# A change to a kernel

A Trainium2 kernel in Tile for eight cores. Each change is traced through the code before it is run; then its result is given, and at the end why.

## The inputs

From the reference program:

~~~python
D_MODEL = 1024
BATCH = 1
SEQ = 256
DEPTH = 2
N_MIXERS = 2
ALPHA = (2 * DEPTH) ** 0.25
BETA = (8 * DEPTH) ** -0.25
LN_EPS = 1e-5
D_FF = 2816
GM_WIDTH = 3 * D_MODEL
GM_CHUNK = 128
GM_GROUPS = 16
GM_GCH = GM_WIDTH // GM_GROUPS
HEAD_DIM = 64
N_HEADS = D_MODEL // HEAD_DIM
N_KV = 4
HPG = N_HEADS // N_KV
CMP_BLOCK = 32
CMP_STRIDE = 16
CMP_HIDDEN = 256
SLC_BLOCK = 64
SLC_TOP = 16
WINDOW = 512
Q_BLOCK = 128
ROPE_THETA = 10000.0
NEG = -1e30
NSA_COLS = N_HEADS * HEAD_DIM + 6 * N_KV * HEAD_DIM + 3 * N_HEADS
kernel_name = 'hybrid_gmlp_nsa_macaron_deepnorm'
_first_inputs = setup_float32
_narrow_inputs = setup_float32
_drawn_inputs = setup_float32
def setup_float32(seed: int = 0) -> dict:
    key = jax.random.key(0)
    kx, k0, k1 = jax.random.split(key, 3)
    out = {'x': jax.random.normal(kx, (BATCH, SEQ, D_MODEL), jnp.float32)}
    out.update(_layer(k0, 'l0_', 0))
    out.update(_layer(k1, 'l1_', 1))
    return out
def setup_float32(seed=0):
    import zlib
    import numpy as np
    out = dict(_first_inputs(seed))
    spreads = {}
    factors = {'l0_ln1_g': 5.372,
     'l0_ln1_b': 5.1,
     'l0_gm_ln_g': 8.0,
     'l0_gm_ln_b': 8.0,
     'l0_ln2_g': 5.856,
     'l0_ln2_b': 5.371,
     'l0_ln3_g': 5.567,
     'l0_ln3_b': 5.403,
     'l1_ln1_g': 5.599,
     'l1_ln1_b': 5.219,
     'l1_nsa_cmp_pe_k': 8.0,
     'l1_nsa_cmp_w1_k': 2.751,
     'l1_nsa_cmp_pe_v': 19.074,
     'l1_ln2_g': 28.674,
     'l1_ln2_b': 27.176,
     'l1_ln3_g': 31.964,
     'l1_ln3_b': 30.361}
    for name, (base, spread) in spreads.items():
        noise = np.random.default_rng([zlib.crc32(name.encode()), seed]).standard_normal(out[name].shape)
        drawn = base * np.exp(spread * noise) if base else spread * noise
        out[name] = __import__('jax').numpy.asarray(drawn.astype(out[name].dtype))
    for name, factor in factors.items():
        out[name] = (out[name] * factor).astype(out[name].dtype)
    return out
def setup_float32(seed=0):
    out = dict(_narrow_inputs(seed))
    wider = {'l1_ln2_g': 4.68, 'l1_ln2_b': 4.68, 'l1_ln3_g': 6.34, 'l1_ln3_b': 6.35}
    for name, times in wider.items():
        mean = out[name].mean()
        out[name] = (mean + times * (out[name] - mean)).astype(out[name].dtype)
    return out
def setup_float32(seed=0):
    import zlib
    import numpy as np
    out = dict(_drawn_inputs(seed))
    spreads = {}
    factors = {}
    for name, (base, spread) in spreads.items():
        noise = np.random.default_rng([zlib.crc32(name.encode()), seed]).standard_normal(out[name].shape)
        drawn = base * np.exp(spread * noise) if base else spread * noise
        out[name] = __import__('jax').numpy.asarray(drawn.astype(out[name].dtype))
    for name, factor in factors.items():
        out[name] = (out[name] * factor).astype(out[name].dtype)
    return out
def setup_inputs():
    return {k: jnp.asarray(v).astype(jnp.bfloat16) for k, v in setup_float32(0).items()}
~~~

## The kernel

This version passes the check below.

~~~python
import math
import ml_dtypes
import numpy as np
import concourse.bass as bass
from concourse import mybir
BF = mybir.dt.bfloat16
FH = mybir.dt.float16
F32 = mybir.dt.float32
ACT = mybir.ActivationFunctionType
ALU = mybir.AluOpType
AX = mybir.AxisListType
ENG = mybir.EngineType
GROUPS = [list(range(8))]
ALPHA = 4.0 ** 0.25
EPS = 1e-5
NSUB = 6
CORES = ("core_a", "core_b", "hbm")
def input_shard_spec():
    spec = {}
    for l in (0, 1):
        for f in (1, 2):
            spec[f"l{l}_ffn{f}_w_out"] = (CORES, None)
    spec["l0_gm_ln_g"] = (CORES,)
    spec["l0_gm_ln_b"] = (CORES,)
    spec["l0_gm_w_s"] = (CORES, None, None)
    spec["l0_gm_b_s"] = (CORES, None)
    spec["l0_gm_w_out"] = (CORES, None)
    spec["l1_nsa_w_out"] = (CORES, None)
    return spec
def _consts():
    p = np.arange(128)
    eye = np.eye(128, dtype=np.float32)
    causal = np.where(p[None, :] <= p[:, None], 0.0, -1e30).astype(np.float32)
    n = np.arange(16)
    cm = []
    for x in (0, 1):
        t = 128 * x + p
        ok = (16 * n + 31)[None, :] <= t[:, None]
        ok &= (n < 15)[None, :]
        cm.append(np.tile(np.where(ok, 0.0, -1e30).astype(np.float32), (1, 2)))
    tril = (p[None, :] <= p[:, None]).astype(np.float32)
    cb = np.concatenate([causal, causal, cm[0], cm[1], tril], axis=1)
    ce = np.concatenate([eye, 0.5 * eye], axis=1)
    bm = ((p[:, None] // 8) == (p[None, :] // 8)).astype(np.float32) / 8.0
    cs = np.concatenate([bm, np.zeros((128, 1)), np.full((128, 1), EPS), np.full((128, 1), -0.5)], axis=1)
    freq = (10000.0 ** (-np.arange(32, dtype=np.float32) / np.float32(32))).astype(np.float32)
    cols = []
    for x in (0, 1):
        ang = (128 * x + p).astype(np.float32)[:, None] * freq[None, :]
        c, s = np.cos(ang), np.sin(ang)
        c64 = np.concatenate([c, c], axis=1)
        s64 = np.concatenate([-s, s], axis=1)
        cols.append(np.concatenate([0.125 * c64, 0.125 * c64, c64, c64], axis=1))
        cols.append(np.concatenate([0.125 * s64, 0.125 * s64, s64, s64], axis=1))
    angc = (16 * n + 31).astype(np.float32)[None, :] * freq[p % 32][:, None]
    cols += [np.cos(angc), np.sin(angc)]
    cols.append((p >= 31).astype(np.float32)[:, None])
    cf = np.concatenate(cols, axis=1).astype(np.float32)
    return ce.astype(ml_dtypes.bfloat16), cb.astype(ml_dtypes.bfloat16), cs.astype(np.float32), cf
NEED = {0: 0, 1: 7, 2: 13, 3: 19, 4: 33, 5: 39}
PACE = {("R", 0, 0): 2, ("R", 0, 1): 2, ("G", 0, 0): 3, ("G", 0, 1): 1}
for _i in (2, 3, 4, 5):
    for _X in (0, 1):
        PACE["R", _i, _X] = 3
FFN_AT = {-1: 1, 2: 1, 3: 1, 7: 1}
AT = {1: {-1: 1, 2: 1, 4: 1, 5: 1}, 2: FFN_AT, 3: FFN_AT, 4: {-1: 1, 0: 1, 1: 1, 2: 1}, 5: FFN_AT}
class Kern:
    def __init__(self, tc, ins, outs):
        self.tc, self.nc, self.ins, self.out = tc, tc.nc, ins, outs[0]
    def mm(self, out, lhsT, rhs, start, stop):
        return self.nc.tensor.matmul(out, lhsT, rhs, start=start, stop=stop)
    def ps(self, shape, dt=F32, tag="mm"):
        return self.psum[tag].tile(shape, dt, name=tag, tag=tag)
    def wk(self, shape, dt, tag):
        pool = self.work1 if tag in ("ra", "rb", "hx", "hq", "pexp", "pb", "pT", "pc", "gsq", "gz", "gwr", "part0", "part1", "gv0", "gv1", "gu0", "gu1") else self.work
        return pool.tile(shape, dt, name=tag, tag=tag)
    def load(self, out, in_):
        d = self.nc.sync.dma_start(out=out, in_=in_)
        if self.gate is not None:
            info = mybir.DependencyInfo(mybir.DependencyClass.Sync, mybir.DependencyReason.DATA)
            self.tc.add_manual_dep(d.ins, self.gate.ins.name, info, reason="paced load")
    def release(self, n, gate):
        self.gate = gate
        for _ in range(min(n, len(self.loads))):
            self.loads.pop(0)()
        self.gate = None
    def ffn_chunks(self, l, f):
        ins, pid = self.ins, self.pid
        src = ins[f"l{l}_ffn{f}_w_in"].rearrange("(a p) f -> p a f", p=128)
        s2 = ins[f"l{l}_ffn{f}_w_out"]
        def win(a, q):
            def go():
                if (a, q) == (0, 0):
                    self.w[f"ffn{l}{f}"] = (self.fw.tile([128, 8, 2, 352], BF, name="wi", tag="wi"),
                                            self.fw.tile([128, 3, 1024], BF, name="wo", tag="wo"))
                wi = self.w[f"ffn{l}{f}"][0]
                self.load(wi[:, a:a + 4, q, :], src[:, a:a + 4, bass.ds(pid * 352 + 2816 * q, 352)])
            return go
        def wo2():
            wo = self.w[f"ffn{l}{f}"][1]
            self.load(wo[:, 0:2, :], s2[0:256, :].rearrange("(a p) f -> p a f", p=128))
            self.load(wo[0:96, 2, :], s2[256:352, :])
        return [win(0, 0), win(0, 1), win(4, 0), win(4, 1), wo2]
    def gm_chunks(self):
        ins, pp, pid = self.ins, self.pers, self.pid
        wv = pp.tile([128, 8, 384], BF, name="gwv")
        wu = pp.tile([128, 8, 384], BF, name="gwu")
        wgo = pp.tile([96, 4, 1024], BF, name="gwo")
        ws = pp.tile([128, 2, 128], BF, name="gws")
        gG = pp.tile([128, 384], BF, name="gG")
        gB = pp.tile([128, 384], BF, name="gB")
        bsr = pp.tile([128, 2, 128], BF, name="bsr")
        self.nc.gpsimd.memset(bsr[:], 0.0)
        src = ins["l0_gm_w_in"].rearrange("(a p) f -> p a f", p=128)
        self.w["gm"] = (wv, wu, wgo, ws, gG, gB, bsr)
        def small():
            self.load(self.cb[:], self.cbd[:, :])
            self.load(ws[:], ins["l0_gm_w_s"].rearrange("g t s -> t g s"))
            self.load(gG[:], ins["l0_gm_ln_g"][:].partition_broadcast(128))
            self.load(gB[:], ins["l0_gm_ln_b"][:].partition_broadcast(128))
            self.load(bsr[0:1, :, :], ins["l0_gm_b_s"][:, :].unsqueeze(0))
        def win(w, a, off):
            return lambda: self.load(w[:, a:a + 4, :], src[:, a:a + 4, bass.ds(pid * 384 + off, 384)])
        return [win(wv, 0, 3072), win(wv, 4, 3072), win(wu, 0, 0), win(wu, 4, 0), small,
                lambda: self.load(wgo[:], ins["l0_gm_w_out"].rearrange("(a p) f -> p a f", p=96))]
    def nsa_chunks(self):
        ins, pp, pid = self.ins, self.pers, self.pid
        wn = pp.tile([128, 8, 648], BF, name="wn")
        src = ins["l1_nsa_w_in"].rearrange("(a p) f -> p a f", p=128)
        grp = pid // 2
        w1 = pp.tile([128, 2, 16, 256], BF, name="w1")
        w2 = pp.tile([128, 2, 2, 64], BF, name="w2")
        pe = pp.tile([16, 2, 128], BF, name="pe")
        wno = pp.tile([128, 1024], BF, name="wno")
        self.w["nsa"] = (wn, w1, w2, pe, wno)
        def q():
            self.load(wn[:, :, 0:128], src[:, :, bass.ds(pid * 128, 128)])
            self.load(wn[:, :, 384:390], src[:, :, bass.ds(pid * 6 + 2560, 6)])
        def kv(j, c0):
            return lambda: self.load(wn[:, :, c0:c0 + 64], src[:, :, bass.ds(grp * 64 + 1024 + 256 * j, 64)])
        def small():
            for k, c in enumerate("kv"):
                self.load(pe[:, k, :], ins[f"l1_nsa_cmp_pe_{c}"].rearrange("(j l) d -> j (l d)", l=2))
                self.load(w2[:, k], ins[f"l1_nsa_cmp_w2_{c}"].rearrange("(b p) d -> p b d", p=128))
        def cw(k, h):
            s1 = ins[f"l1_nsa_cmp_w1_{'kv'[k]}"].rearrange("(j l) d h -> (l d) j h", l=2)
            return lambda: self.load(w1[:, k, h:h + 8, :], s1[:, h:h + 8, :])
        return [small] + [cw(k, h) for k in (0, 1) for h in (0, 8)] + [q] + \
            [kv(j, c0) for j, c0 in ((0, 392), (1, 520), (2, 128), (4, 192), (3, 256), (5, 320))] + \
            [lambda: self.load(self.cf[:], self.cfd[:, :]), lambda: self.load(wno[:], ins["l1_nsa_w_out"][:, :])]
    def lnp_chunk(self, i):
        def go():
            l, k = i // 3, i % 3 + 1
            for j, w in enumerate(("g", "b")):
                src = self.ins[f"l{l}_ln{k}_{w}"].rearrange("(g c) -> g c", c=128)
                src = src.unsqueeze(0).broadcast_to([16, 8, 128])
                self.load(self.lnp[:, 2 * i + j, :], src)
        return go
    def setup(self):
        nc, ins, pp = self.nc, self.ins, self.pers
        self.pid = nc.sync.partition_id()
        self.gate = None
        self.w = {}
        ce_np, cb_np, cs_np, cf_np = _consts()
        ced = nc.inline_tensor(ce_np, name="kce")
        csd = nc.inline_tensor(cs_np, name="kcs")
        self.cbd = nc.inline_tensor(cb_np, name="kcb")
        self.cfd = nc.inline_tensor(cf_np, name="kcf")
        ce = pp.tile([128, ce_np.shape[1]], BF, name="ce")
        cs = pp.tile([128, cs_np.shape[1]], F32, name="cs")
        self.cb = pp.tile([128, cb_np.shape[1]], BF, name="cb")
        self.cf = pp.tile([128, cf_np.shape[1]], F32, name="cf")
        self.lnp = pp.tile([128, 12, 128], BF, name="lnp")
        xt = pp.tile([128, 2, 1024], BF, name="xt")
        xres = pp.tile([128, 2, 128], BF, name="xres")
        x = ins["x"]
        nc.scalar.preload_act_table(ACT.Silu)
        nc.scalar.dma_start(out=ce[:], in_=ced[:, :])
        f01 = self.ffn_chunks(0, 1)
        nc.sync.dma_start(out=xt[:, 0, :], in_=x[0, 0:128, :])
        f01[0]()
        f01[1]()
        nc.sync.dma_start(out=xt[:, 1, :], in_=x[0, 128:256, :])
        f01[2]()
        f01[3]()
        f01[4]()
        for X in (0, 1):
            nc.scalar.dma_start(
                out=xres[:, X, :],
                in_=x[0][bass.ds(nc.scalar.partition_id() * 16 + 128 * X, 16), :].rearrange("t (g c) -> (t g) c", c=128))
        nc.scalar.dma_start(out=cs[:], in_=csd[:, :])
        self.lnp_chunk(0)()
        self.loads = self.gm_chunks()
        self.loads.insert(5, self.lnp_chunk(1))
        f02 = self.ffn_chunks(0, 2)
        self.loads += f02 + [self.lnp_chunk(2)] + self.ffn_chunks(1, 1) + [self.lnp_chunk(3)] + self.nsa_chunks() + \
            [self.lnp_chunk(4)] + self.ffn_chunks(1, 2) + [self.lnp_chunk(5)]
        self.nload = len(self.loads)
        self.ident = ce[:, 0:128]
        self.halfI = ce[:, 128:256]
        self.identh = pp.tile([128, 128], FH, name="identh")
        self.causal2 = self.cb[:, 0:256].rearrange("p (h s) -> p h s", h=2)
        self.cmask = [self.cb[:, 256 + 32 * X:288 + 32 * X].rearrange("p (h n) -> p h n", h=2) for X in (0, 1)]
        self.tril = self.cb[:, 320:448]
        self.bm = cs[:, 0:128]
        self.epsc = cs[:, 128:130]
        self.mhalf = cs[:, 130:131]
        self.cos = [self.cf[:, 512 * X:256 + 512 * X] for X in (0, 1)]
        self.sin = [self.cf[:, 256 + 512 * X:512 + 512 * X] for X in (0, 1)]
        self.cosc = self.cf[:, 1024:1040]
        self.sinc = self.cf[:, 1040:1056]
        self.anym = self.cf[:, 1056:1057]
        warm = pp.tile([128, 512], BF, name="warm")
        nc.vector.memset(warm[:], 0.0)
        self.warm = warm
        self.heat(10)
        nc.vector.tensor_copy(self.identh[:], self.ident)
        self.xt, self.xres = xt, xres
        self.x0T = pp.tile([128, 2, 8, 128], BF, name="x0T")
        self.res = [None, None]
    def heat(self, n):
        wp = self.ps([128, 512])
        for _ in range(n):
            self.mm(wp[:], self.warm[:, 0:128], self.warm[:], True, True)
    def xT0(self, X):
        nc = self.nc
        tp = self.ps([128, 8, 128], BF, "s")
        for g in range(8):
            nc.tensor.transpose(tp[:, g, :], self.xt[:, X, g * 128:(g + 1) * 128], self.ident)
        nc.vector.tensor_copy(self.x0T[:, X, 0:4, :], tp[:, 0:4, :])
        nc.scalar.copy(self.x0T[:, X, 4:8, :], tp[:, 4:8, :])
    def split_residual(self, xf, X):
        nc = self.nc
        hi = self.wk([128, 128], BF, f"rhi{X}")
        lo = self.wk([128, 128], BF, f"rlo{X}")
        nc.scalar.mul(hi[:], xf, ALPHA)
        nc.vector.scalar_tensor_tensor(lo[:], xf, ALPHA, hi[:], ALU.mult, ALU.subtract)
        self.res[X] = (hi, lo)
    def xs(self, i, X, g):
        if i == 0:
            return self.x0T[:, X, g, :]
        if i in (1, 4):
            return self.ag[i - 1][X][:].rearrange("p r (t g) -> p (r t) g", g=8)[:, :, g]
        return self.ag[i - 1][X][:, :, g * 16:(g + 1) * 16]
    def bcast(self, dst, src, **kw):
        sem = self.sems[self.nsem]
        self.nsem += 1
        n = self.cc.remote_dma_broadcast_einops(dst, src, remote_sem=sem, **kw)
        self.cc.wait_inc(sem, n, acquire=[dst])
    def rsdt(self, i):
        return FH if i < 5 else BF
    def rsv(self, i, X):
        ap = self.rs[i][X][:]
        return ap if i < 5 else ap.bitcast(BF)
    def out_proj(self, i, X, terms):
        nc = self.nc
        part = self.wk([128, 1024], self.rsdt(i), f"part{X}")
        o = [self.ps([128, 256]) for _ in range(4)]
        nt = len(terms)
        first = nt - 1 if nt == 3 else nt // 2
        order = [(n, k) for n in (0, 1) for k in range(first)] + [(n, k) for n in (0, 1) for k in range(first, nt)] +             [(n, k) for n in (2, 3) for k in range(nt)]
        for q, (n, k) in enumerate(order):
            l, r = terms[k]
            self.mm(o[n][:], l, r[:, n * 256:(n + 1) * 256], k == 0, k == nt - 1)
            if k == nt - 1:
                c = n * 256
                if n % 2:
                    g = nc.scalar.copy(part[:, c:c + 256], o[n][:])
                else:
                    nc.vector.tensor_copy(part[:, c:c + 256], o[n][:])
            if q % 2 and q < len(order) - 1:
                yield
        self.bcast(self.rsv(i, X), part[:], rearrange="R (S t) (g c) -> S (t g) R c", sizes={"t": 16, "g": 8})
        self.release(PACE.get(("R", i, X), 2), g)
    def hmul(self, h, hT, b):
        nc = self.nc
        m = (128, 128, 96)[b]
        sg = self.wk([128, 128], F32, "sg")
        nc.scalar.activation(sg[0:m], h[0][0:m], ACT.Silu)
        nc.vector.tensor_mul(hT[0:m, b, :], sg[0:m], h[1][0:m])
    def ffn(self, i, X, l, f):
        wi, wo = self.w[f"ffn{l}{f}"]
        hT = self.wk([128, 3, 128], BF, f"hT{X}")
        for b in range(3):
            m = (128, 128, 96)[b]
            h = [self.ps([128, 128]), self.ps([128, 128])]
            for q in range(2):
                for g in range(8):
                    self.mm(h[q][0:m, :], wi[:, g, q, b * 128:b * 128 + m], self.xs(i, X, g), g == 0, g == 7)
                if q == 0:
                    yield
            self.hmul(h, hT, b)
            yield
        terms = [(hT[0:m, b, :], wo[0:m, b, :]) for b, m in enumerate((128, 128, 96))]
        yield from self.out_proj(i, X, terms)
    def ffn0_in(self, X, a):
        wi, _ = self.w["ffn01"]
        if a == 0:
            self.h0 = getattr(self, "h0", {})
            self.h0[X] = [self.ps([128, 2, 128], F32, t) for t in (("mm", "mm", "mm"), ("mm", "mm", "y"))[X]]
        for q in range(2):
            for b in range(3):
                m = (128, 128, 96)[b]
                for g in range(a, a + 4):
                    self.mm(self.h0[X][b][0:m, q, :], wi[:, g, q, b * 128:b * 128 + m], self.xs(0, X, g),
                            g == 0 and q == 0, g == 7 and q == 1)
    def ffn0_out(self, X):
        _, wo = self.w["ffn01"]
        hT = self.wk([128, 3, 128], BF, f"hT{X}")
        for b in range(3):
            self.hmul([self.h0[X][b][:, q, :] for q in (0, 1)], hT, b)
        yield from self.out_proj(0, X, [(hT[0:m, b, :], wo[0:m, b, :]) for b, m in enumerate((128, 128, 96))])
    def gm_pre(self):
        nc = self.nc
        wv, wu, wgo, ws, gG, gB, bsr = self.w["gm"]
        wm = self.pers.tile([128, 2, 128], BF, name="gwm")
        self.gwT = self.pers.tile([128, 2, 128], BF, name="gwT")
        for g in range(2):
            nc.vector.tensor_mul(wm[:, g, :], ws[:, g, :], self.tril)
        tp = self.ps([128, 2, 128], BF, "s")
        for g in range(2):
            nc.tensor.transpose(tp[:, g, :], wm[:, g, :], self.ident)
        nc.vector.tensor_copy(self.gwT[:], tp[:])
        self.one0 = self.pers.tile([128, 96], BF, name="one0")
        nc.gpsimd.memset(self.one0[:], 0.0)
        nc.gpsimd.memset(self.one0[0:1, :], 1.0)
    def gm(self, i, X):
        nc = self.nc
        wv, wu, wgo, ws, gG, gB, bsr = self.w["gm"]
        vp = self.ps([128, 384])
        for g in range(8):
            self.mm(vp[:], self.xs(i, X, g), wv[:, g, :], g == 0, g == 7)
            if g == 3:
                yield
        v = self.wk([128, 384], F32, f"gv{X}")
        st = self.wk([128, 2], F32, f"gst{X}")
        sq = self.wk([128, 384], F32, "gsq")
        nc.scalar.activation(v[:], vp[:], ACT.Gelu_apprx_tanh, accum_out=st[:, 0:1])
        gt = nc.vector.scalar_tensor_tensor(sq[:], v[:], 1.0, v[:], ALU.mult, ALU.mult, accum_out=st[:, 1:2])
        self.bcast(self.gst[X][:], st[:], repeat="R p f -> S p R f")
        self.release(PACE.get(("S", i, X), 1), gt)
        yield
        up = self.ps([96, 4, 128])
        for j in range(4):
            for g in range(8):
                self.mm(up[:, j, :], wu[:, g, j * 96:(j + 1) * 96], self.xs(i, X, g), g == 0, g == 7)
            if j == 2:
                s2 = self.wk([128, 2], F32, "gs2")
                nc.vector.tensor_reduce(s2[:], self.gst[X][:].rearrange("p r k -> p k r"), AX.X, ALU.add)
                mu = self.wk([128, 1], F32, "gmu")
                nc.vector.tensor_scalar(mu[:], s2[:, 0:1], 1.0 / 3072, None, ALU.mult)
                e2 = self.wk([128, 1], F32, "ge2")
                nc.vector.tensor_scalar(e2[:], s2[:, 1:2], 1.0 / 3072, EPS, ALU.mult, ALU.add)
                va = self.wk([128, 1], F32, "gva")
                nc.vector.scalar_tensor_tensor(va[:], mu[:], mu[:, 0:1], e2[:], ALU.mult, ALU.subtract, reverse1=True)
                rs = self.wk([128, 1], F32, "grs")
                nc.gpsimd.tensor_tensor(rs[:], va[:], self.mhalf, ALU.pow)
                nc.vector.scalar_tensor_tensor(v[:], v[:], mu[:, 0:1], gG[:], ALU.subtract, ALU.mult)
                z = self.wk([128, 384], FH, "gz")
                nc.vector.tensor_scalar(z[:], v[:], rs[:, 0:1], None, ALU.mult)
            if j == 0 and X == 0:
                self.gm_pre()
            if j < 3:
                yield
        u = self.wk([96, 4, 128], F32, f"gu{X}")
        nc.scalar.activation(u[:], up[:], ACT.Gelu_apprx_tanh)
        sp = self.ps([96, 4, 128])
        for j in range(4):
            cs = slice(j * 96, (j + 1) * 96)
            self.mm(sp[:, j, :], gB[:, cs], self.gwT[:, j // 2, :], j == 0, False)
            self.mm(sp[:, j, :], self.one0[:], bsr[:, j // 2, :], False, False)
        yield
        for j in range(4):
            cs = slice(j * 96, (j + 1) * 96)
            self.mm(sp[:, j, :], z[:, cs], self.gwT[:, j // 2, :], False, j == 3)
        uv = self.wk([96, 4, 128], BF, f"guv{X}")
        for j in (0, 2):
            nc.vector.tensor_mul(uv[:, j:j + 2, :], sp[:, j:j + 2, :], u[:, j:j + 2, :])
        yield
        yield from self.out_proj(i, X, [(uv[:, j, :], wgo[:, j, :]) for j in range(4)])
    def nsa_pre(self):
        nc, pp = self.nc, self.pers
        wn, w1, w2, pe, wno = self.w["nsa"]
        for c0 in (392, 520):
            nc.gpsimd.tensor_copy(wn[:, :, c0 + 64:c0 + 128], wn[:, :, c0:c0 + 64])
        peT = pp.tile([128, 2, 16], BF, name="peT")
        tp = self.ps([128, 2, 16], BF, "s")
        for k in range(2):
            nc.tensor.transpose(tp[:, k, :], pe[:, k, :], self.ident[0:16, 0:16])
        nc.vector.tensor_copy(peT[:], tp[:])
        bp = self.ps([128, 4], F32, "s")
        for k in range(2):
            for hb in range(2):
                for j in range(16):
                    self.mm(bp[:, 2 * k + hb:2 * k + hb + 1], w1[:, k, j, hb * 128:(hb + 1) * 128],
                            peT[:, k, j:j + 1], j == 0, j == 15)
        self.cbias = pp.tile([128, 4], F32, name="cbias")
        nc.vector.tensor_copy(self.cbias[:], bp[:])
        self.w2kd = pp.tile([128, 2, 2, 64], BF, name="w2kd")
        self.w2kr = pp.tile([128, 2, 2, 64], BF, name="w2kr")
        self.w2v = pp.tile([128, 2, 64], BF, name="w2v")
        nc.gpsimd.tensor_scalar(self.w2v[:], w2[:, 1], 0.5, None, ALU.mult)
        for h in range(2):
            nc.gpsimd.tensor_scalar(self.w2kd[:, :, h, :], w2[:, 0], 0.5, None, ALU.mult)
            nc.gpsimd.tensor_scalar(self.w2kr[:, :, h, 0:32], w2[:, 0, :, 32:64], -0.5, None, ALU.mult)
            nc.gpsimd.tensor_scalar(self.w2kr[:, :, h, 32:64], w2[:, 0, :, 0:32], 0.5, None, ALU.mult)
        def zt(shape, name, dt=BF):
            t = pp.tile(shape, dt, name=name)
            nc.gpsimd.memset(t[:], 0.0)
            return t
        self.KC2 = pp.tile([128, 2, 256], BF, name="KC2")
        self.hk = zt([128, 2, 16], "hk", FH)
        self.hv = zt([128, 2, 2, 32], "hv", FH)
        self.Kc = zt([128, 2, 16], "Kc", FH)
        self.vbd = zt([128, 128], "vbd")
        self.pcm = [zt([128, 128], f"pcm{X}") for X in (0, 1)]
        self.KS = pp.tile([128, 2, 2, 2, 128], FH, name="KS")
        self.VS = zt([128, 2, 2, 2, 128], "VS")
        self.rt = [zt([128, 5, 128], f"rt{X}", FH) for X in (0, 1)]
    def nsa(self, i, X):
        nc = self.nc
        wn, w1, w2, pe, wno = self.w["nsa"]
        pr = self.ps([128, 512])
        for g in range(8):
            self.mm(pr[:, 0:390], self.xs(i, X, g), wn[:, g, 0:390], g == 0, g == 7)
        yield
        kc = self.ps([128, 2, 128])
        for k in range(2):
            for g in range(8):
                self.mm(kc[:, k, :], wn[:, g, 392 + 128 * k:520 + 128 * k], self.xs(i, X, g), g == 0, g == 7)
        rt = self.rt[X]
        ra = self.wk([128, 4, 64], F32, "ra")
        rb = self.wk([128, 4, 64], F32, "rb")
        pv = pr[:, 0:256].rearrange("p (h d) -> p h d", d=64)
        sn = self.sin[X].rearrange("p (h d) -> p h d", d=64)
        nc.vector.tensor_mul(ra[:], pv, self.cos[X].rearrange("p (h d) -> p h d", d=64))
        nc.vector.tensor_mul(rb[:, :, 0:32], pv[:, :, 32:64], sn[:, :, 0:32])
        nc.vector.tensor_mul(rb[:, :, 32:64], pv[:, :, 0:32], sn[:, :, 32:64])
        nc.vector.tensor_add(rt[:, 0, :], ra[:, 0:2, :].rearrange("p h d -> p (h d)"), rb[:, 0:2, :].rearrange("p h d -> p (h d)"))
        rk = rt[:, 1:5, :].rearrange("p (b h) d -> p b h d", h=2)
        for h in range(2):
            nc.vector.tensor_add(rk[:, :, h, 64 * h:64 * h + 64], ra[:, 2:4, :], rb[:, 2:4, :])
        vv = pr[:, 256:384].rearrange("p (b d) -> p b d", d=64)
        for h in range(2):
            nc.scalar.copy(self.VS[:, :, X, h, 64 * h:64 * h + 64], vv)
        sig = self.wk([128, 2, 3], F32, "sig")
        nc.scalar.activation(sig[:], pr[:, 384:390].rearrange("p (h b) -> p h b", b=3), ACT.Tanh, scale=0.5)
        nc.vector.tensor_scalar(sig[:], sig[:], 0.5, 0.5, ALU.mult, ALU.add)
        if X == 0:
            nc.vector.tensor_scalar(sig[:, :, 0], sig[:, :, 0], self.anym, None, ALU.mult)
        nc.scalar.copy(self.KC2[0:64, :, 128 * X:128 * X + 128], kc[0:64])
        if X == 0:
            nc.scalar.copy(self.KC2[64:128, :, 0:127], kc[64:128, :, 1:128])
        else:
            nc.scalar.copy(self.KC2[64:128, :, 127:255], kc[64:128])
        tp = self.ps([128, 5, 128], FH)
        for s in range(5):
            nc.tensor.transpose(tp[:, s, :], rt[:, s, :], self.identh[:])
        qT = self.wk([128, 128], FH, "qT")
        nc.vector.tensor_copy(qT[:], tp[:, 0, :])
        nc.vector.tensor_copy(self.KS[:, 0, X], tp[:, 1:3, :])
        nc.scalar.copy(self.KS[:, 1, X], tp[:, 3:5, :])
        yield
        n0, cnt = ((0, 7), (7, 8))[X]
        hp = self.ps([128, 4, 16])
        for k in range(2):
            for hb in range(2):
                for j in range(16):
                    a = 16 * n0 + 2 * j
                    self.mm(hp[:, 2 * k + hb, 0:cnt], w1[:, k, j, hb * 128:(hb + 1) * 128],
                            self.KC2[:, k, a:a + 16 * (cnt - 1) + 1:16], j == 0, j == 15)
        sc = []
        for b in range(2):
            s = self.ps([128, 2, 256])
            for kb in range(X + 1):
                ks = s[:, :, kb * 128:(kb + 1) * 128]
                self.mm(ks, qT[:], self.KS[:, b, kb], True, kb < X)
                if kb == X:
                    self.mm(ks, self.ident, self.causal2, False, True)
            sc.append(s)
        yield
        nk = 128 * (X + 1)
        hx = self.wk([128, 4, 16], F32, "hx")
        hq = self.wk([128, 4, 16], F32, "hq")
        c4 = (slice(None), slice(None), slice(0, cnt))
        nc.vector.tensor_tensor(hx[c4], hp[c4], self.cbias[:].unsqueeze(2).to_broadcast([128, 4, cnt]), ALU.add)
        nc.vector.tensor_mul(hq[c4], hx[c4], hx[c4])
        nc.vector.tensor_scalar(hq[c4], hq[c4], 0.044715, 1.0, ALU.mult, ALU.add)
        nc.vector.tensor_mul(hq[c4], hq[c4], hx[c4])
        nc.scalar.activation(hq[c4], hq[c4], ACT.Tanh, scale=0.7978845608028654)
        nc.vector.scalar_tensor_tensor(self.hk[:, :, n0:n0 + cnt], hq[:, 0:2, 0:cnt], 1.0, hx[:, 0:2, 0:cnt], ALU.add, ALU.mult)
        for h in range(2):
            nc.vector.scalar_tensor_tensor(self.hv[:, :, h, n0:n0 + cnt], hq[:, 2:4, 0:cnt], 1.0, hx[:, 2:4, 0:cnt], ALU.add, ALU.mult)
        nm = self.wk([128, 3, 2], F32, "nm")
        sm = self.wk([128, 2, 3], F32, "sm")
        pe_ = self.wk([128, 2, 2, 256], F32, "pexp")
        for b in range(2):
            nc.vector.tensor_reduce(nm[:, 1 + b, :], sc[b][:, :, 0:nk], AX.X, ALU.max, negate=True)
            for h in range(2):
                nc.scalar.activation(pe_[:, b, h, 0:nk], sc[b][:, h, 0:nk], ACT.Exp, bias=nm[:, 1 + b, h:h + 1],
                                     accum_out=sm[:, h, 1 + b:2 + b])
        ck = self.ps([128, 2, 16])
        for q, wq in enumerate((self.w2kd, self.w2kr)):
            for hb in range(2):
                self.mm(ck[:, q, :], wq[:, hb].rearrange("p h d -> p (h d)"), self.hk[:, hb, :], hb == 0, hb == 1)
        cv = self.ps([64, 64])
        for hb in range(2):
            self.mm(cv[:], self.hv[:, hb].rearrange("p h n -> p (h n)"), self.w2v[:, hb, :], hb == 0, hb == 1)
        k1 = self.wk([128, 16], F32, "k1")
        k2 = self.wk([128, 16], F32, "k2")
        nc.vector.tensor_mul(k1[:], ck[:, 0, :], self.cosc)
        nc.vector.tensor_mul(k2[:], ck[:, 1, :], self.sinc)
        for h in range(2):
            hs = slice(64 * h, 64 * h + 64)
            nc.vector.tensor_add(self.Kc[hs, h, :], k1[hs], k2[hs])
            nc.scalar.copy(self.vbd[32 * h:32 * h + 32, 64 * h:64 * h + 64], cv[32 * h:32 * h + 32, :])
        scc = self.ps([128, 2, 16])
        self.mm(scc[:], qT[:], self.Kc[:], True, False)
        self.mm(scc[:], self.ident, self.cmask[X], False, True)
        yield
        nc.vector.tensor_reduce(nm[:, 0, :], scc[:], AX.X, ALU.max, negate=True)
        pc = self.wk([128, 2, 16], F32, "pc")
        for h in range(2):
            nc.scalar.activation(pc[:, h, :], scc[:, h, :], ACT.Exp, bias=nm[:, 0, h:h + 1], accum_out=sm[:, h, 0:1])
        r = self.wk([128, 2, 3], F32, "rr")
        nc.vector.reciprocal(r[:], sm[:])
        nc.vector.tensor_mul(r[:], r[:], sig[:])
        pb = self.wk([128, 2, 2, 256], BF, "pb")
        for b in range(2):
            for h in range(2):
                nc.vector.tensor_scalar(pb[:, b, h, 0:nk], pe_[:, b, h, 0:nk], r[:, h, 1 + b:2 + b], None, ALU.mult)
        for h in range(2):
            nc.vector.tensor_scalar(self.pcm[X][:, 32 * h:32 * h + 16], pc[:, h, :], r[:, h, 0:1], None, ALU.mult)
        tiles = [(b, h, kb) for b in range(2) for h in range(2) for kb in range(X + 1)]
        t1 = self.ps([128, len(tiles), 128], BF)
        t2 = self.ps([128, 128], BF, "s")
        for k, (b, h, kb) in enumerate(tiles):
            nc.tensor.transpose(t1[:, k, :], pb[:, b, h, kb * 128:(kb + 1) * 128], self.ident)
        nc.tensor.transpose(t2[:], self.pcm[X][:], self.ident)
        pT = self.wk([128, 9, 128], BF, "pT")
        half = len(tiles) // 2
        nc.vector.tensor_copy(pT[:, 0:half, :], t1[:, 0:half, :])
        nc.scalar.copy(pT[:, half:2 * half, :], t1[:, half:2 * half, :])
        nc.vector.tensor_copy(pT[:, 8, :], t2[:])
        yield
        op = self.ps([128, 128])
        for k, (b, h, kb) in enumerate(tiles):
            self.mm(op[:], self.VS[:, b, kb, h, :], pT[:, k, :], k == 0, False)
        self.mm(op[:], self.vbd[:], pT[:, 8, :], False, True)
        oT = self.wk([128, 128], BF, "oT")
        nc.vector.tensor_copy(oT[:], op[:])
        yield
        yield from self.out_proj(i, X, [(oT[:], wno[:])])
    def ln(self, i, X, last):
        nc = self.nc
        y = self.ps([128, 128], F32, "y")
        hi, lo = self.res[X]
        self.mm(y[:], self.ident, hi[:], True, False)
        self.mm(y[:], self.ident, lo[:], False, False)
        yield
        lam = self.ident if i in (1, 4) else self.halfI
        rs = self.rsv(i, X)
        for r in range(8):
            self.mm(y[:], lam, rs[:, r, :], False, r == 7)
        bst = self.wk([128, 6], F32, "bst")
        sums = self.wk([128, 2], F32, "sums")
        nc.vector.bn_stats(bst[:], y[:])
        nc.vector.bn_aggr(sums[:], bst[:])
        nc.vector.scalar_tensor_tensor(sums[:, 1:2], sums[:, 0:1], sums[:, 0:1], sums[:, 1:2], ALU.mult, ALU.add)
        st = self.ps([128, 2], F32, "s")
        self.mm(st[:], self.bm, self.epsc, True, False)
        yield
        self.mm(st[:], self.bm, sums[:], False, True)
        mu = self.wk([128, 1], F32, "mu")
        nc.vector.tensor_copy(mu[:], st[:, 0:1])
        va = self.wk([128, 1], F32, "va")
        nc.vector.scalar_tensor_tensor(va[:], mu[:], mu[:, 0:1], st[:, 1:2], ALU.mult, ALU.subtract, reverse1=True)
        rstd = self.wk([128, 1], F32, "rstd")
        nc.gpsimd.tensor_tensor(rstd[:], va[:], self.mhalf, ALU.pow)
        z = self.wk([128, 128], F32, "z")
        nc.vector.scalar_tensor_tensor(z[:], y[:], st[:, 0:1], self.lnp[:, 2 * i, :], ALU.subtract, ALU.mult)
        xb = self.wk([128, 128], BF if last else FH, "xbl" if last else "xb")
        nc.vector.scalar_tensor_tensor(xb[:], z[:], rstd[:, 0:1], self.lnp[:, 2 * i + 1, :], ALU.mult, ALU.add)
        yield
        if last:
            self.bcast(self.fin[X][:], xb[:], repeat="R p f -> S p R f")
            dst = self.out[0, X * 128:(X + 1) * 128, :].rearrange("(r t) (g c) -> (t g) r c", t=16, c=128)
            nc.sync.dma_start(out=dst, in_=self.fin[X][:])
            return
        tp = self.ps([128, 128], FH, "s")
        nc.tensor.transpose(tp[:], xb[:], self.identh[:])
        xo = self.wk([128, 128], FH, f"xo{X}")
        if i in (0, 3):
            gt = nc.vector.tensor_copy(xo[:], tp[:])
        else:
            gt = nc.vector.tensor_copy(xo[:].rearrange("c (g t) -> c g t", g=8), tp[:].rearrange("c (t g) -> c g t", g=8))
        self.bcast(self.ag[i][X][:], xo[:], repeat="R p f -> S p R f")
        self.release(PACE.get(("G", i, X), 1), gt)
        yield
        xf = self.wk([128, 128], F32, "xf")
        nc.vector.scalar_tensor_tensor(xf[:], z[:], rstd[:, 0:1], self.lnp[:, 2 * i + 1, :], ALU.mult, ALU.add)
        self.split_residual(xf[:], X)
        yield
    def stage(self, i, X):
        if X == 0:
            self.release(NEED[i] - (self.nload - len(self.loads)), None)
        if i == 1:
            return self.gm(i, X)
        if i == 4:
            return self.nsa(i, X)
        return self.ffn(i, X, i // 3, 1 + (i % 3) // 2)
    def run(self):
        nc = self.nc
        def weave(main, side, at):
            for k in [-1] + list(range(99)):
                if k >= 0 and next(main, 0) == 0:
                    break
                for _ in range(at.get(k, 0)):
                    next(side, None)
            for _ in side:
                pass
        last = NSUB - 1
        self.xT0(0)
        self.ffn0_in(0, 0)
        self.xT0(1)
        self.ffn0_in(1, 0)
        self.ffn0_in(0, 4)
        weave(self.ffn0_out(0), iter(()), {})
        self.ffn0_in(1, 4)
        for X in (0, 1):
            self.split_residual(self.xres[:, X, :], X)
        weave(self.ffn0_out(1), iter(()), {})
        pre = {1: self.gm_pre, 3: self.nsa_pre}
        table = {0: ACT.Gelu_apprx_tanh, 1: ACT.Silu, 3: ACT.Exp, 4: ACT.Silu}
        carry = self.ln(0, 0, last == 0)
        next(carry)
        next(carry)
        if 0 < last:
            nc.scalar.preload_act_table(table[0])
        self.heat(8)
        next(carry)
        self.heat(6)
        next(carry)
        self.heat(8)
        for _ in carry:
            pass
        for i in range(1, NSUB):
            at = AT[i]
            weave(self.stage(i, 0), self.ln(i - 1, 1, False), at)
            weave(self.stage(i, 1), self.ln(i, 0, i == last), at)
            if i in table and i < last:
                nc.scalar.preload_act_table(table[i])
            if i == 3 and last > 3:
                self.nsa_pre()
        for _ in self.ln(last, 1, True):
            pass
    def go(self):
        tc, nc = self.tc, self.nc
        with tc.sbuf_pool(name="pers", bufs=1) as self.pers, tc.sbuf_pool(name="work", bufs=2) as self.work, \
                tc.sbuf_pool(name="fw", bufs=3) as self.fw, tc.sbuf_pool(name="work1", bufs=1) as self.work1, \
                tc.psum_pool(name="pmm", bufs=5) as pmm, tc.psum_pool(name="py", bufs=1) as py, \
                tc.psum_pool(name="psm", bufs=2) as psm:
            self.psum = {"mm": pmm, "y": py, "s": psm}
            pp = self.pers
            two = [[pp.tile([128, 8, 128], FH, name=f"rs{i}{X}") for X in (0, 1)] for i in range(2)]
            self.rs = [two[i % 2] for i in range(NSUB)]
            twog = [[pp.tile([128, 8, 128], FH, name=f"ag{i}{X}") for X in (0, 1)] for i in range(2)]
            self.ag = [twog[i % 2] for i in range(NSUB - 1)]
            self.fin = [pp.tile([128, 8, 128], BF, name=f"fin{X}") for X in (0, 1)]
            self.gst = [pp.tile([128, 8, 2], F32, name=f"gstr{X}") for X in (0, 1)]
            shared = [t[:] for row in two + twog for t in row] + [t[:] for t in self.fin]
            n = 4 * NSUB
            if NSUB > 1:
                shared += [t[:] for t in self.gst]
                n += 2
            with tc.collective(replica_groups=GROUPS, shared_outs=shared, sems=n) as self.cc:
                self.sems, self.nsem = self.cc.sems, 0
                with tc.manual_schedule(engines={ENG.PE, ENG.Activation, ENG.DVE, ENG.Pool, ENG.SP}):
                    self.setup()
                    self.run()
def kernel(tc, ins, outs):
    Kern(tc, ins, outs).go()
~~~

## The check

Each version is built for the chip and then run in the instruction-level simulator with its race detector on. The run must end, and the outputs must be finite and agree with the reference within bounds. A version can fail by a data race, a semaphore race, a deadlock, NaN or inf, wrong values, a read of memory that it has not written, or a refusal by the build. The simulator fills memory that was never written with NaN and refuses most reads of bytes that still belong to an earlier tile. Tile gives a tile its slot at its first write; tiles of one tag take their slots in the order in which the code first writes them, while other ready work may be reordered; a deadlock over slots is found when the kernel is built.

## Change 1, to the kernel above

~~~diff
--- before.py
+++ after.py
@@ -41,8 +41,8 @@
     tril = (p[None, :] <= p[:, None]).astype(np.float32)
     cb = np.concatenate([causal, causal, cm[0], cm[1], tril], axis=1)
     ce = np.concatenate([eye, 0.5 * eye], axis=1)
-    bm = ((p[:, None] // 8) == (p[None, :] // 8)).astype(np.float32) / 8.0
-    cs = np.concatenate([bm, np.zeros((128, 1)), np.full((128, 1), EPS), np.full((128, 1), -0.5)], axis=1)
+    bm = ((p[:, None] // 8) == (p[None, :] // 8)).astype(np.float32) * 4.0
+    cs = np.concatenate([bm, np.zeros((128, 1)), np.full((128, 1), 128.0 * EPS), np.full((128, 1), -0.5)], axis=1)
     freq = (10000.0 ** (-np.arange(32, dtype=np.float32) / np.float32(32))).astype(np.float32)
     cols = []
     for x in (0, 1):
@@ -62,7 +62,7 @@
 for _i in (2, 3, 4, 5):
     for _X in (0, 1):
         PACE["R", _i, _X] = 3
-FFN_AT = {-1: 1, 2: 1, 3: 1, 7: 1}
+FFN_AT = {-1: 1, 3: 1, 6: 1, 12: 1}
 AT = {1: {-1: 1, 2: 1, 4: 1, 5: 1}, 2: FFN_AT, 3: FFN_AT, 4: {-1: 1, 0: 1, 1: 1, 2: 1}, 5: FFN_AT}
 class Kern:
     def __init__(self, tc, ins, outs):
@@ -218,6 +218,7 @@
         self.xt, self.xres = xt, xres
         self.x0T = pp.tile([128, 2, 8, 128], BF, name="x0T")
         self.res = [None, None]
+        self.lnG = [None, None]
     def heat(self, n):
         wp = self.ps([128, 512])
         for _ in range(n):
@@ -287,8 +288,8 @@
             for q in range(2):
                 for g in range(8):
                     self.mm(h[q][0:m, :], wi[:, g, q, b * 128:b * 128 + m], self.xs(i, X, g), g == 0, g == 7)
-                if q == 0:
-                    yield
+                    if g == 3 or (g == 7 and q == 0):
+                        yield
             self.hmul(h, hT, b)
             yield
         terms = [(hT[0:m, b, :], wo[0:m, b, :]) for b, m in enumerate((128, 128, 96))]
@@ -555,6 +556,8 @@
         nc = self.nc
         y = self.ps([128, 128], F32, "y")
         hi, lo = self.res[X]
+        self.lnG[X] = self.wk([128, 128], BF, f"lnG{X}")
+        nc.gpsimd.tensor_scalar(self.lnG[X][:], self.lnp[:, 2 * i, :], 64.0, 0.0, ALU.mult, ALU.add)
         self.mm(y[:], self.ident, hi[:], True, False)
         self.mm(y[:], self.ident, lo[:], False, False)
         yield
@@ -563,22 +566,24 @@
         for r in range(8):
             self.mm(y[:], lam, rs[:, r, :], False, r == 7)
         bst = self.wk([128, 6], F32, "bst")
-        sums = self.wk([128, 2], F32, "sums")
+        sq = self.wk([128, 2], F32, "sq")
         nc.vector.bn_stats(bst[:], y[:])
-        nc.vector.bn_aggr(sums[:], bst[:])
-        nc.vector.scalar_tensor_tensor(sums[:, 1:2], sums[:, 0:1], sums[:, 0:1], sums[:, 1:2], ALU.mult, ALU.add)
+        nc.vector.scalar_tensor_tensor(sq[:], bst[:, 1::3], 64.0, bst[:, 1::3], ALU.mult, ALU.mult)
         st = self.ps([128, 2], F32, "s")
         self.mm(st[:], self.bm, self.epsc, True, False)
         yield
-        self.mm(st[:], self.bm, sums[:], False, True)
-        mu = self.wk([128, 1], F32, "mu")
-        nc.vector.tensor_copy(mu[:], st[:, 0:1])
+        self.mm(st[:], self.bm, bst[:, 1:3], False, False)
+        self.mm(st[:], self.bm, bst[:, 4:6], False, False)
+        for q in (0, 1):
+            self.mm(st[:, 1:2], self.bm, sq[:, q:q + 1], False, q == 1)
         va = self.wk([128, 1], F32, "va")
-        nc.vector.scalar_tensor_tensor(va[:], mu[:], mu[:, 0:1], st[:, 1:2], ALU.mult, ALU.subtract, reverse1=True)
+        nc.vector.scalar_tensor_tensor(va[:], st[:, 0:1], st[:, 0:1], st[:, 1:2], ALU.mult, ALU.subtract, reverse1=True)
         rstd = self.wk([128, 1], F32, "rstd")
         nc.gpsimd.tensor_tensor(rstd[:], va[:], self.mhalf, ALU.pow)
+        mu = self.wk([128, 1], F32, "mu")
+        nc.vector.tensor_scalar(mu[:], st[:, 0:1], 1.0 / 64, None, ALU.mult)
         z = self.wk([128, 128], F32, "z")
-        nc.vector.scalar_tensor_tensor(z[:], y[:], st[:, 0:1], self.lnp[:, 2 * i, :], ALU.subtract, ALU.mult)
+        nc.vector.scalar_tensor_tensor(z[:], y[:], mu[:, 0:1], self.lnG[X][:], ALU.subtract, ALU.mult)
         xb = self.wk([128, 128], BF if last else FH, "xbl" if last else "xb")
         nc.vector.scalar_tensor_tensor(xb[:], z[:], rstd[:, 0:1], self.lnp[:, 2 * i + 1, :], ALU.mult, ALU.add)
         yield
@@ -595,7 +600,7 @@
         else:
             gt = nc.vector.tensor_copy(xo[:].rearrange("c (g t) -> c g t", g=8), tp[:].rearrange("c (t g) -> c g t", g=8))
         self.bcast(self.ag[i][X][:], xo[:], repeat="R p f -> S p R f")
-        self.release(PACE.get(("G", i, X), 1), gt)
+        self.release(PACE.get(("G", i, X), 0), gt)
         yield
         xf = self.wk([128, 128], F32, "xf")
         nc.vector.scalar_tensor_tensor(xf[:], z[:], rstd[:, 0:1], self.lnp[:, 2 * i + 1, :], ALU.mult, ALU.add)
~~~

### Trace

1. The hunks in order.
 - `_consts`: `bm` goes from 1/8 to 4.0 on the 8x8 blocks, and the eps column becomes `128.0 * EPS`.
 - `FFN_AT` gets new weave indices.
 - `setup` gains the list `lnG`.
 - `ffn` yields at `g == 3` too.
 - `ln` makes a new SBUF tile `lnG{X}` ([128,128] BF) with a Pool op that reads `lnp[:, 2 * i, :]`.
 - `ln` statistics: `bn_aggr` goes, `sq` is new, and four matmuls go into `st` (tag "s"). `va` now reads `st` directly, and `mu` comes after it.
 - `release(PACE.get(("G", i, X), 0), gt)`: the default falls from 1 to 0, so fewer loads are popped from `self.loads`.

2. Arithmetic of the statistics. The slice `bst[:, 1::3]` takes columns 1 and 4, the even and odd means if the record is (count, mean, count x variance) twice; the Trainium skill does not give the layout. Then `sq` is 64·mean² for each half. `st[:,0]` is 4·Σ over 8 partitions of (me+mo) = 4·16·μ = 64μ. `st[:,1]` is 4·8·128·EPS + 4·Σx² = 4096(EPS + E[x²]). `va` is 4096(var+EPS), `rstd` is 1/64 of the old value, and `lnG` is 64·g. The factors cancel, and scaling bf16 by 64 is exact.

3. PSUM flags of `st`. The eps matmul has start True, so it clears the bits of its bank and sets those of columns 0 and 1. The two [128,2] matmuls and the two into `st[:, 1:2]` have start False, so they accumulate; the last has stop True. The readers follow all of them in code. No other group shares the tile's bank. This closes on the start flag of the eps matmul.

4. Operands of `va`: `scalar_tensor_tensor(va[:], st[:, 0:1], st[:, 0:1], st[:, 1:2], ...)`. in0 and in1 are both tensor inputs in PSUM; the middle one is a pointer scalar. The Trainium skill's PSUM page says a VectorE instruction may take at most one tensor input from PSUM, and that the second of two is read as zeros with no error. On the chip `va` would be -(64μ)², and the -0.5 power of that is not a finite real. Whether the builder refuses this, or the simulator models it, is not shown in printed lines. It stays open as a fault that may or may not surface.

5. `lnG` and space. Two tags times 2 slots of 256 bytes make 1 KiB. A rough sum of the pools is near 198 KiB, against about 208 usable, so space is not at risk. The Pool op has SBUF operands only. Its reader `z` follows in the same generator, and Tile tracks the dependency.

6. Does the early read of `lnp` precede its load? The load list must be numbered. `gm_chunks` gives 6, with `lnp_chunk(1)` inserted at 5: indices 0-6. `f02` is 7-11, lnp2 is 12, layer 1 ffn1 is 13-17, lnp3 is 18. `nsa_chunks` is 19-32: small 19, cw 20-23, q 24, kv(0,392) 25, kv(1,520) 26, the other four kv 27-30, cf 31, wno 32. lnp4 is 33, ffn12 is 34-38, lnp5 is 39. `ln(4, 0)` starts after `out_proj(4,0)`, which releases 3 beyond the 33 of `NEED[4]`, so index 33 is in. `ln(5, 0)` likewise follows R(5,0), which pops 39. The `lnp` reads are safe.

7. The lower G default, counted through the run. R(0,0) 2, R(0,1) 2, G(0,0) 3 total 7. `stage(1,0)` wants 7 and adds none. S(1,0) 1 gives 8, G(0,1) 1 gives 9, R(1,0) 2 gives 11. S(1,1) 1 gives 12, G(1,0) now adds 0, R(1,1) 2 gives 14. `NEED[2]` is 13, so `release` gets -1 and pops none. G(1,1) 0, R(2,0) 3 gives 17; G(2,0) 0, R(2,1) 3 gives 20. `NEED[3]` is 19, so none are popped. G(2,1) 0, R(3,0) 3 gives 23; G(3,0) 0, R(3,1) 3 gives 26.

8. What runs next? After both weaves of i = 3, `run` has `if i == 3 and last > 3: self.nsa_pre()`. That comes before `stage(4, 0)`, whose `release(NEED[4] - ...)` would lift the count to 33. So `nsa_pre` is traced with 26 loads issued, indices 0-25.

9. What does `nsa_pre` read? The line `for c0 in (392, 520): nc.gpsimd.tensor_copy(wn[:, :, c0 + 64:c0 + 128], wn[:, :, c0:c0 + 64])`. Columns 392-455 come from index 25, which is issued. Columns 520-583 come from index 26, `kv(1, 520)`, which is not. `pe`, `w1` and `w2` come from indices 19-23 and are in. In the old version the five G releases (1,0), (1,1), (2,0), (2,1) and (3,0) added 5, so the count was 31 and index 26 was present. The new count is one short.

10. Could dependency tracking repair the order? Dependencies follow tracing order, so the later DMA into 520-583 becomes a write after the read and waits for the copy. `wn` is in the "pers" pool with one slot and nothing else writes those columns, so the copy's source is memory that was never written, on every schedule. The duplicate in columns 584-647 then keeps that data and feeds rows 64-127 of `kc` for k = 1, then `KC2`, `hv` and `cv`.

11. Remaining places. The extra yields give `ffn` at least 12 resumption points before `out_proj`, and `weave` drains its side at the end, so every generator finishes. With `FFN_AT` at -1, 3, 6, 12 the G point falls elsewhere, but G pops 0 there and the count is unchanged. The fourth `wi` slot user (ffn12) needs ffn01's slot, long released, so no slot cycle appears.

12. Weighing. The unwritten read of `wn[:, :, 520:584]` follows from counting and does not depend on the schedule. The NaN it carries would reach the output if the read itself were let through. The two PSUM inputs of `va` are a rival that would come earlier if the builder checks for them, which the printed lines do not show. The forecast is that the run stops at the Pool copy in `nsa_pre`, on bytes never written.

Verdict before the run: it reads memory that it has not written, or goes out of bounds (chance of passing: 4 in 100).

### Result

The version was refused by the build.

~~~text
ValueError: I-427: both tensor inputs of this Vector instruction are in PSUM, and the engine takes the second as zeros. Copy one of them to SBUF first
I-427 was traced at kernel.py:645
~~~

## Trying a fix

Step 4 found it: I-427 at line 645 is `va`, with `st[:, 0:1]` and `st[:, 1:2]` both in PSUM. `st[:, 0:1]` is to be copied to SBUF first. Steps 7 to 9's shortfall at `nsa_pre`, 26 loads where 27 are needed, is mended too.

~~~diff
--- before.py
+++ after.py
@@ -59,5 +59,5 @@
     return ce.astype(ml_dtypes.bfloat16), cb.astype(ml_dtypes.bfloat16), cs.astype(np.float32), cf
 NEED = {0: 0, 1: 7, 2: 13, 3: 19, 4: 33, 5: 39}
-PACE = {("R", 0, 0): 2, ("R", 0, 1): 2, ("G", 0, 0): 3, ("G", 0, 1): 1}
+PACE = {("R", 0, 0): 2, ("R", 0, 1): 2, ("G", 0, 0): 3, ("G", 0, 1): 1, ("G", 3, 0): 1}
 for _i in (2, 3, 4, 5):
     for _X in (0, 1):
@@ -578,5 +578,7 @@
             self.mm(st[:, 1:2], self.bm, sq[:, q:q + 1], False, q == 1)
         va = self.wk([128, 1], F32, "va")
-        nc.vector.scalar_tensor_tensor(va[:], st[:, 0:1], st[:, 0:1], st[:, 1:2], ALU.mult, ALU.subtract, reverse1=True)
+        m64 = self.wk([128, 1], F32, "m64")
+        nc.vector.tensor_copy(m64[:], st[:, 0:1])
+        nc.vector.scalar_tensor_tensor(va[:], m64[:], m64[:, 0:1], st[:, 1:2], ALU.mult, ALU.subtract, reverse1=True)
         rstd = self.wk([128, 1], F32, "rstd")
         nc.gpsimd.tensor_tensor(rstd[:], va[:], self.mhalf, ALU.pow)
~~~

`va` now has one PSUM input and still equals 4096 times variance plus EPS. The `("G", 3, 0)` entry brings 27 loads before `nsa_pre`, so index 26, `kv(1, 520)`, is traced first; stage 4 then adds 6 to reach 33. The new tile takes little space. The remaining risk is the assumed `bst` layout, the strided slice or another build rule. A pass is likely. Chance of passing: 82 in 100.

The patched version passed the check.

The run confirms that the patched version builds and agrees with the reference; it was not run on a chip. The patch cures the refused operands and keeps the scaled statistics. The column it copies holds 64 times the mean. The rule did not require that column: a copy of `st[:, 1:2]` would also have left one tensor input in PSUM. No run tested the `("G", 3, 0)` entry alone, so its need rests on the count. It gives up the zero G default at that one point; raising `NEED[3]` to 21 would also bring 27 loads before `nsa_pre`.

## Why change 1 failed

The deciding rule is that a Vector instruction may take at most one tensor input from PSUM, pointer scalars not counted. The PSUM page of the Trainium skill states it. Before the change, `nc.vector.tensor_copy(mu[:], st[:, 0:1])` protected these lines: `va` took its first input and its scalar from that SBUF copy, so the second column of `st` was its one PSUM tensor.

On a chip. The build refuses this version, so no program exists and nothing reaches a chip.

The trace in hindsight. Step 4 found the instruction and quoted the right rule, then left it open with "Whether the builder refuses this, or the simulator models it, is not shown in printed lines". Step 12 then ranked it below the unwritten read. That ordering is the error: the operands break a stated hardware rule on every schedule, and the check's own text lists refusal by the build as a failure and builds each version before running it. A refusal would therefore be met before any read of `wn` could be judged.

Steps 7 to 10 recount correctly, but what they found is a second fault of the failing version that no run showed, since the build stopped first. The patched version mends it with one more load released at G(3,0), so index 26 is traced before `nsa_pre`.

Step 5's "near 198 KiB" was given without a sum, so the printed step does not support it. The 1 KiB of growth does recount, and the conclusion that space is not at risk holds, since the patched version keeps the `lnG` tiles and builds.

To carry over. When an edit drops an SBUF copy and feeds a PSUM slice straight into a Vector instruction, count its tensor inputs in PSUM, leaving pointer scalars out. Two break a stated operand rule, and a build refusal ranks before any fault that needs a run.
